# A change to a kernel

A Trainium2 kernel in Tile. Each change is traced through the code before it is run; then its result is given, and at the end why.

## The inputs

From the reference program:

~~~python
D_MODEL = 1024
BATCH = 1
SEQ = 256
DEPTH = 1
GRID_W = 64
CTX_LEN = 256
HGRN_HEADS = 4
HGRN_DK = 128
HGRN_DV = 128
HGRN_W = HGRN_HEADS * HGRN_DK
GLA_HEADS = 4
GLA_DK = 64
GLA_DV = 128
GLA_WK = GLA_HEADS * GLA_DK
GLA_WV = GLA_HEADS * GLA_DV
GLA_GATE_RANK = 16
GLA_GATE_NORMALIZER = 16.0
CHUNK = 64
IN_SIZES = (HGRN_W, HGRN_W, HGRN_W, HGRN_W, HGRN_W,
            GLA_WK, GLA_WK, GLA_WV, GLA_GATE_RANK, GLA_GATE_RANK, GLA_WV,
            D_MODEL, D_MODEL)
IN_DIM = sum(IN_SIZES)
N_EXPERTS = 32
TOP_K = 4
D_EXPERT = 1024
SWIGLU_LIMIT = 7.0
SWIGLU_ALPHA = 1.702
MOE_BLOCK = 256
NORM_EPS = 1e-6
kernel_name = "hybrid_hgrn2_gla_moe_prefix_dit"
_drawn_inputs = setup_inputs
def setup_inputs(seed: int = 0) -> dict:
    key = jax.random.key(seed)
    ks = jax.random.split(key, 27)
    nrm = lambda k, shape, s: jax.random.normal(k, shape, jnp.float32) * s
    gain = lambda k, shape: 1.0 + 0.02 * jax.random.normal(k, shape, jnp.float32)
    D, E, F = D_MODEL, N_EXPERTS, D_EXPERT
    return {
        "x": nrm(ks[0], (BATCH, SEQ, D), 1.0),
        "c": nrm(ks[1], (BATCH, D), 1.0),
        "ctx": nrm(ks[2], (BATCH, CTX_LEN, D), 1.0),
        "c_ctx": nrm(ks[3], (D,), 1.0),
        "w_ada": nrm(ks[4], (DEPTH, D, 6 * D), 0.5 * D ** -0.5),
        "b_ada": nrm(ks[5], (DEPTH, 6 * D), 0.01),
        "g_pre_mix": gain(ks[6], (DEPTH, D)),
        "g_post_mix": gain(ks[7], (DEPTH, D)),
        "g_pre_ffn": gain(ks[8], (DEPTH, D)),
        "g_post_ffn": gain(ks[9], (DEPTH, D)),
        "w_in": nrm(ks[10], (DEPTH, D, IN_DIM), D ** -0.5),
        "hgrn_lb": nrm(ks[11], (DEPTH + 1, 2, HGRN_W), 0.1),
        "hgrn_norm_w": gain(ks[12], (DEPTH, HGRN_DV)),
        "gla_gk_w2": nrm(ks[13], (DEPTH, 2, GLA_GATE_RANK, GLA_WK), GLA_GATE_RANK ** -0.5),
        "gla_gk_b": nrm(ks[14], (DEPTH, 2, GLA_WK), 0.1),
        "gla_norm_w": gain(ks[15], (DEPTH, GLA_DV)),
        "w_up_a": nrm(ks[16], (DEPTH, HGRN_W, D), HGRN_W ** -0.5),
        "w_up_b": nrm(ks[17], (DEPTH, GLA_WV, D), GLA_WV ** -0.5),
        "w_o": nrm(ks[18], (DEPTH, D, D), D ** -0.5),
        "w_router": nrm(ks[19], (DEPTH, D, E), D ** -0.5),
        "b_router": nrm(ks[20], (DEPTH, E), 0.01),
        "w_gate": nrm(ks[21], (DEPTH, E, D, F), D ** -0.5),
        "b_gate": nrm(ks[22], (DEPTH, E, F), 0.01),
        "w_up": nrm(ks[23], (DEPTH, E, D, F), D ** -0.5),
        "b_up": nrm(ks[24], (DEPTH, E, F), 0.01),
        "w_down": nrm(ks[25], (DEPTH, E, F, D), F ** -0.5),
        "b_down": nrm(ks[26], (DEPTH, E, D), 0.01),
    }
def setup_inputs(seed=0):
    import zlib
    import numpy as np
    out = dict(_drawn_inputs(seed))
    spreads = {}
    factors = {'g_post_mix': 4.354,
     'g_post_ffn': 8.0,
     'hgrn_norm_w': 7.767,
     'gla_norm_w': 4.674,
     'b_router': 2.9,
     'b_gate': 8.0,
     'b_up': 8.0,
     'b_down': 8.0}
    for name, (base, spread) in spreads.items():
        noise = np.random.default_rng([zlib.crc32(name.encode()), seed]).standard_normal(out[name].shape)
        drawn = base * np.exp(spread * noise) if base else spread * noise
        out[name] = __import__('jax').numpy.asarray(drawn.astype(out[name].dtype))
    for name, factor in factors.items():
        out[name] = (out[name] * factor).astype(out[name].dtype)
    return out
~~~

## The kernel

This version passes the check below. Parts that the changes do not touch are left out, as marked.

~~~python
from contextlib import ExitStack
import concourse.bass as bass
import concourse.tile as tile
from concourse import mybir
from concourse.masks import make_identity
from concourse._compat import with_exitstack
F32 = mybir.dt.float32
F32R = mybir.dt.float32r
I32 = mybir.dt.int32
BF16 = mybir.dt.bfloat16
U32 = mybir.dt.uint32
AF = mybir.ActivationFunctionType
ALU = mybir.AluOpType
AX = mybir.AxisListType
ENG = mybir.EngineType
PSUM = bass.MemoryType.PSUM
P = 128
D = 1024
KT = D // P
L = 256
T = 512
NB = T // P
EPS = 1e-6
NE = 32
SLOTS = 64
BASE = 32
NG = 2
UNIT = 2048
URGENT = 2000
RING_A = 4
RING_B = 8
RING_C = 4
RING_X = 2
RING_D = 3
REST = 12
ROWS_ACT = 4
BLOCKS = (0, 2, 1, 3)
C_ZB, C_IA, C_OGA, C_QB, C_VB, C_R, C_OGB, C_MGA, C_MGB = (
# ... lines 39 to 48 left out
):
    nc = tc.nc
    dbg = dbg or (lambda name, ap: None)
    def bcast_row(ap, n):
        return bass.AP(tensor=ap.tensor, offset=ap.offset, ap=[[0, P], [1, n]])
    def mm(o, a, b, start, stop):
        nc.tensor.matmul(o, lhsT=a, rhs=b, start=start, stop=stop, skip_group_check=True)
    def mm3(o, a, b, start, stop):
        mm(o, a[0], b[0], start, False)
        mm(o, a[0], b[1], False, False)
        mm(o, a[1], b[0], False, stop)
    def tr(o, i, n=P):
        nc.tensor.transpose(o, i, ident[:n, :n])
    const = ctx.enter_context(tc.tile_pool(name="const", bufs=1, side="left"))
    rings = [ctx.enter_context(tc.tile_pool(name="ring_a", bufs=RING_A, side="left"))]
    slots = [0] * RING_A
    scan_ctx = ExitStack()
    scan = scan_ctx.enter_context(tc.tile_pool(name="scan", bufs=1, side="left"))
    mix_ctx, mid_ctx = ExitStack(), ExitStack()
    mix = mix_ctx.enter_context(tc.tile_pool(name="mix", bufs=1, side="right"))
    mid = mid_ctx.enter_context(tc.tile_pool(name="mid", bufs=1, side="right"))
    ps_ctx = ExitStack()
    pb = ps_ctx.enter_context(tc.tile_pool(name="pb", bufs=3, space=PSUM))
    px = ps_ctx.enter_context(tc.tile_pool(name="px", bufs=2, space=PSUM))
    psc = ps_ctx.enter_context(tc.tile_pool(name="psc", bufs=1, space=PSUM))
    po = ps_ctx.enter_context(tc.tile_pool(name="po", bufs=2, space=PSUM))
# ... lines 75 to 77 left out
    def cols(key, w, c0, n=256):
        stream.append((key, w[:, c0:c0 + n].rearrange("(kt p) n -> p kt n", p=P)))
    def rows_(key, w, k0, n):
        stream.append((key, w[k0 * P:(k0 + n) * P, :].rearrange("(kt p) n -> p kt n", p=P)))
    def load_more():
        while at["load"] < min(at["done"] + len(slots), len(stream)):
            key, src = stream[at["load"]]
            pool = rings[slots[at["turn"] % len(slots)]]
            at["turn"] += 1
            t = pool.tile([P, UNIT], F32, name="wt")
            v = t.rearrange("p (k n) -> p k n", k=src.shape[1])
            nc.sync.dma_start(v, src)
            loaded[key] = v
            at["load"] += 1
    def ring(name, n):
        return ctx.enter_context(tc.tile_pool(name=name, bufs=n, side="left", reuse_waits="tile"))
    def grow(pool, n):
        rings.append(pool)
        slots[:] = [len(rings) - 1] * n + slots[at["turn"] % len(slots):] + slots[:at["turn"] % len(slots)]
        at["turn"] = 0
    def take(key, hold=False):
        assert stream[at["take"]][0] == key, (stream[at["take"]][0], key)
        if not hold:
            at["done"] = at["take"]
        load_more()
        at["take"] += 1
        return loaded.pop(key)
    def both(name, w, c0):
        for h in range(2):
            cols(f"{name}{h}", w, c0 + 256 * h)
    def ada_col(j, h):
        cols(f"ada{j}{h}", w_ada[0], 512 * j + 256 * h)
    later = [(j, h) for j in (6, 7, 8, 9, 4, 5, 10, 11) for h in range(2)]
    spread = {}
    def unit(name, h, w, c0, ada=0):
        cols(f"{name}{h}", w, c0 + 256 * h)
        spread[f"{name}{h}"] = [later.pop(0) for _ in range(min(ada, len(later)))]
        for j, i in spread[f"{name}{h}"]:
            ada_col(j, i)
# ... lines 117 to 130 left out
    def expert_units(nm, e):
        w = {"g": w_gate, "u": w_up, "d": w_down}[nm]
        for k in range(4):
            if nm == "d" and e == NE - 1:
                cols(f"{nm}{e}{k}", w[0, e], 256 * BLOCKS[k])
            else:
                rows_(f"{nm}{e}{k}", w[0, e], 2 * k, 2)
# ... lines 138 to 146 left out
    x_sb = mid.tile([P, 2, D], F32, name="v_a")
    ctx_sb = mid.tile([P, 2, D], F32, name="v_b")
# ... lines 149 to 151 left out
    rows = scan.tile([116, P], F32, name="rows")
# ... lines 153 to 158 left out
    ident = const.tile([P, P], F32, name="ident")
    make_identity(nc, ident)
    ones = scan.tile([P, P], F32, name="ones")
    nc.vector.memset(ones, 1.0)
    half = const.tile([P, 8], F32, name="half")
    nc.vector.memset(half, -0.5)
    mask_f = scan.tile([P, P], F32, name="mask_f")
    mask_b = scan.tile([P, P], F32, name="mask_b")
# ... lines 167 to 170 left out
    iota_s = const.tile([P, SLOTS], F32, name="iota_s")
    nc.gpsimd.iota(iota_s, pattern=[[1, SLOTS]], base=0, channel_multiplier=0,
                   allow_small_or_imprecise_dtypes=True)
    iota_e = iota_s[:, :NE]
    ones_h = const.tile([P, P], BF16, name="ones_h")
    nc.vector.memset(ones_h, 1.0)
    before_h = const.tile([P, P], BF16, name="before_h")
    nc.gpsimd.affine_select(out=before_h, in_=ones_h, pattern=[[1, P]], compare_op=ALU.is_ge, fill=0.0,
                            base=-1, channel_multiplier=-1)
    sel2 = const.tile([P, 2], F32, name="sel2")
# ... lines 181 to 183 left out
    rmask = scan.tile([P, T], F32, name="rmask")
    nc.vector.memset(rmask, 1.0)
    nc.vector.memset(rmask.rearrange("p (b t) -> p b t", t=P)[:, :, 0:1], 0.0)
    pm = [scan.tile([P, 4, P], F32, name=f"pm{d}") for d in range(2)]
    for d in range(2):
        nc.gpsimd.memset(pm[d], 0.0)
    def rsqrt_mean(dst, ss, n):
        nc.vector.tensor_scalar(dst, ss, 1.0 / n, EPS, op0=ALU.mult, op1=ALU.add)
        nc.gpsimd.tensor_tensor(dst, dst, half[:, :dst.shape[1]], op=ALU.pow)
    par_ps = px.tile([P, 4, P], F32, name="px")
    tr(par_ps[:, 0, 0:116], rows, 116)
    par = const.tile([P, 116], F32, name="par")
# ... lines 196 to 199 left out
    cst = scan.tile([P, KT, 32], F32, name="cst")
    nc.gpsimd.memset(cst, 0.0)
    csig = scan.tile([P, 16], F32, name="csig")
    nc.scalar.activation(csig, c_t, AF.Exp, scale=-1.0)
# ... lines 204 to 208 left out
    c_silu = const.tile([P, KT], F32, name="c_silu")
    nc.vector.tensor_copy(c_silu, cst[:, :, 0])
    one = const.tile([P, 1], F32, name="one")
    nc.vector.memset(one, 1.0)
    xn_t = [scan.tile([P, KT // 2, T], F32, name=nm) for nm in ("lf", "cum")]
    for i in range(4):
        src = (x_sb if i < 2 else ctx_sb)[:, i % 2]
        xn = scan.tile([P, D], F32, name=("kt20", "kt21", "qt0", "qt1")[i])
        ss = scan.tile([P, 1], F32, name="ss", bufs=4)
        nc.scalar.activation(scan.tile([P, D], F32, name=f"sp{i % 2}"), src, AF.Square, accum_out=ss)
        rs = scan.tile([P, 1], F32, name="rs", bufs=4)
        rsqrt_mean(rs, ss, D)
        nc.vector.tensor_scalar(xn, src, rs, None, op0=ALU.mult)
        for g in range(2):
            pt = px.tile([P, 4, P], F32, name="px")
# ... lines 224 to 230 left out
    mod = const.tile([P, 48, 2], F32, name="mod")
    def ada_rows(j, h):
        w = take(f"ada{j}{h}")
        ps = px.tile([P, 512], F32, name="px")
        for k in range(KT):
            g = 32 * (k % 4)
            mm(ps[g:g + 32, 0:256], cst[:, k, :], w[:, k, :], k < 4, k >= 4)
        ar = mix.tile([P, 256], F32, name="ar", bufs=2)
        nc.scalar.copy(ar, ps[:, 0:256])
        return ar
    def ada_cols(j, h):
        ar = ada_rows(j, h)
        pc = px.tile([P, 4, P], F32, name="px")
        for cc in range(2):
            mm(pc[:, cc, 0:2], ar[:, cc * P:(cc + 1) * P], sel2, True, True)
        s = slice(4 * j + 2 * h, 4 * j + 2 * h + 2)
        nc.vector.tensor_tensor(mod[:, s, :], pc[:, 0:2, 0:2], bada_t[:, s].unsqueeze(2).to_broadcast([P, 2, 2]),
                                op=ALU.add)
    def gate_gain(i):
        gc = const.tile([P, KT], F32, name="gc", bufs=2)
        nc.vector.tensor_mul(gc, mod[:, 16 + 24 * i:24 + 24 * i, 0], gains[:, i])
        return gc
    def gate_rows(gc, ps, dst, halves=(0, 1)):
        for g in halves:
            pg = ps()
            for k in range(4):
                mm(pg[:, k * P:(k + 1) * P], gc[:, 4 * g + k:4 * g + k + 1].to_broadcast([P, P]), ident, True, True)
            nc.scalar.copy(dst[:, g * 512:(g + 1) * 512], pg)
    unfinished = []
    def finish_ada():
        while unfinished:
            j, h, part = unfinished.pop(0)
            pc = px.tile([P, 4, P], F32, name="px")
            for cc in range(2):
                mm(pc[:, 0, cc:cc + 1], part[:, cc * P:(cc + 1) * P], one, True, True)
            s = slice(4 * j + 2 * h, 4 * j + 2 * h + 2)
            nc.vector.tensor_add(mod[:, s, 0], pc[:, 0, 0:2], bada_t[:, s])
    def between(key):
        finish_ada()
        for j, h in spread[key]:
            w = take(f"ada{j}{h}")
            part = mix.tile([P, 256], F32, name="ar", bufs=2)
            nc.vector.tensor_scalar(part, w[:, 0], c_silu[:, 0:1], None, op0=ALU.mult)
            for k in range(1, KT):
                nc.vector.scalar_tensor_tensor(part, w[:, k], c_silu[:, k:k + 1], part, op0=ALU.mult, op1=ALU.add)
            unfinished.append((j, h, part))
    def split(src):
        kk, n = src.shape[1:]
        pairs = []
        with tc.high_priority(offset=URGENT):
            for k0 in range(0, kk, kk // 2):
                hi, lo = (mix.tile([P, kk // 2, n], F32R, name=nm, bufs=3) for nm in ("whi", "wlo"))
                s = src[:, k0:k0 + kk // 2]
                nc.scalar.copy(hi, s)
                nc.vector.tensor_sub(lo, s, hi.bitcast(F32))
                pairs += [(hi[:, k], lo[:, k]) for k in range(kk // 2)]
        return pairs
    a1 = scan.tile([P, KT, 2], F32, name="a1")
    h_hi = [(mix, mid)[s].tile([P, KT, L], F32R, name=f"h_hi{s}") for s in range(2)]
    h_lo = [(mix, mid)[s].tile([P, KT, L], F32R, name=f"h_lo{s}") for s in range(2)]
    acc_z = [pb.tile([P, 512], F32, name="pb") for _ in range(3)] + [psc.tile([P, 512], F32, name="psc")]
    acc_q = [po.tile([P, 512], F32, name="po") for _ in range(2)]
    def ada_next(i):
        for j in (i // 2, 2 + i // 2):
            ada_cols(j, i % 2)
# ... lines 296 to 321 left out
    lmax = scan.tile([P, 8], F32, name="lmax")
    nc.vector.tensor_max(lmax, lbv[:, 0], lbv[:, 1])
    lexp = scan.tile([P, 2, 8], F32, name="lexp")
    nc.vector.tensor_sub(lexp, lbv, lmax.unsqueeze(1).to_broadcast([P, 2, 8]))
    nc.scalar.activation(lexp, lexp, AF.Exp)
    lsum = scan.tile([P, 8], F32, name="lsum")
    nc.vector.tensor_add(lsum, lexp[:, 0], lexp[:, 1])
    nc.vector.reciprocal(lsum, lsum)
    lb = scan.tile([P, 8], F32, name="lb")
    oml = scan.tile([P, 8], F32, name="oml")
    nc.vector.tensor_mul(lb, lexp[:, 0], lsum)
    nc.vector.tensor_scalar(oml, lb, -1.0, 1.0, op0=ALU.mult, op1=ALU.add)
    def proj_t(key, both_streams, evac):
        w = split(take(key))
        n = 2 if both_streams else 1
        for m in range(2):
            ps = pb.tile([P, 512], F32, name="pb")
# ... lines 339 to 346 left out
    def proj_m(key, ntok, evac):
        w = split(take(key))
        for t in range(ntok):
            ps = pb.tile([P, 512], F32, name="pb")
            o = ps[:, :256]
            s = slice((t % 2) * P, (t % 2 + 1) * P)
            for k in range(KT):
                mm3(o, (h_hi[t // 2][:, k, s], h_lo[t // 2][:, k, s]), w[k], k == 0, k == KT - 1)
            with tc.high_priority(offset=URGENT):
                evac(t, o)
        between(key)
    def decays(d, lf, n, kt, kk, q_t, esc, kscale):
        cum = scan.tile([P, 4, T], F32, name="cum")
# ... lines 360 to 368 left out
        tot = scan.tile([P, 4, NB], F32, name="tot")[:, :n]
        ref = scan.tile([P, 4, NB], F32, name="ref")[:, :n]
        wx = scan.tile([P, 3, n], F32, name="wx")
# ... lines 372 to 394 left out
        qt = scan.tile([P, n, L], F32, name=f"qt{d}" if n == 4 else "qt2")
        nc.scalar.activation(qt, cum[:, :n, 0:L], AF.Exp, scale=-esc)
        nc.scalar.activation(cum[:, :n], cum[:, :n], AF.Exp, scale=esc)
        ws = scan.tile([P, 3, n], F32, name=f"ws{n}{d}")
        nc.scalar.activation(ws, wx, AF.Exp, scale=esc)
# ... lines 400 to 408 left out
        qz = scan.tile([P, 2, 2, L], F32, name=("q_a", "qz1")[d])
# ... lines 410 to 414 left out
    q_a = scan.tile([P, 4, L], F32, name="q_a")
    br_a = []
    for d in range(2):
        sp = scan.tile([P, 4, T], F32, name=f"sp{d}")
        lf = scan.tile([P, 4, T], F32, name="lf")
        def evac_z(g, o):
            nc.scalar.activation(sp[:, g], o, AF.Sigmoid, scale=-1.0)
            nc.scalar.activation(lf[:, g], o, AF.Sigmoid)
# ... lines 423 to 436 left out
    v_a = mid.tile([P, NB, 512], F32, name="v_a")
    for h in range(2):
        proj_m(f"ia{h}", NB, lambda t, o: nc.scalar.copy(v_a[:, t, h * 256:(h + 1) * 256], o))
    def states(br, n, v):
        gw = 4 // n
        m = P // gw
        res = []
        for d in range(2):
            kt, _, ws = br[d]
            first, second = (0, 1) if d == 0 else (1, 0)
            def keys_t(b):
                pt = px.tile([P, 4, P], F32, name="px")
                for g in range(n):
                    tr(pt[:, g], kt[:, g, b * P:(b + 1) * P])
                ks = scan.tile([P, 4, P], F32, name="ks", bufs=2)
                nc.scalar.copy(ks[:, :n], pt[:, :n])
                return ks
            def outer(blocks):
                kss = [keys_t(b) for b in blocks]
                p_ = px.tile([P, 4, P], F32, name="px")
                for g in range(n):
                    for i, b in enumerate(blocks):
                        for hh in range(gw):
                            hs = slice(m * hh, m * hh + m)
                            h = g * gw + hh
                            mm(p_[hs, g, :], kss[i][:, g, hs], v[:, b, h * P:(h + 1) * P],
                               i == 0, i == len(blocks) - 1)
                return p_[:, :n]
            def wb(i):
                return ws[:, i].unsqueeze(2).to_broadcast([P, n, P])
            sc_ = outer((2, 3))
            s1 = scan.tile([P, n, P], F32, name=f"s1{d}")
            s2 = scan.tile([P, n, P], F32, name=f"s2{d}")
# ... lines 470 to 472 left out
            t_ = scan.tile([P, n, P], F32, name="ks", bufs=2)
# ... lines 474 to 477 left out
    def outputs(br, n, v, st, b):
        gw = 4 // n
        o = po.tile([P, 4, P], F32, name="po")
        ts_ = slice(b * P, (b + 1) * P)
        for d in range(2):
            kt, qt, _ = br[d]
            sc_ = psc.tile([P, 4, P], F32, name="psc")
# ... lines 485 to 495 left out
    def gates(nm, nw):
        g_ = mid.tile([P, 2, 512], F32, name="og")
        nwb = scan.tile([P, P], F32, name="nw", bufs=2)
        nc.scalar.dma_start(nwb, bcast_row(nw[0], P))
        for h in range(2):
            def evac(t, o):
                s = g_[:, t, h * 256:(h + 1) * 256]
                nc.scalar.activation(s, o, AF.Sigmoid)
                nc.vector.tensor_mul(s, s, o)
                s = s.rearrange("p (h v) -> p h v", v=P)
                nc.gpsimd.tensor_tensor(s, s, nwb.unsqueeze(1).to_broadcast([P, 2, P]), op=ALU.mult)
            proj_m(f"{nm}{h}", 2, evac)
        return g_
    def readout(hl, o, b, gate):
        sq = scan.tile([P, 4, P], F32, name="ks", bufs=2)
        nc.scalar.activation(sq, o, AF.Square)
        ss = scan.tile([P, 4], F32, name="ss4", bufs=2)
        nc.vector.tensor_reduce(ss, sq, axis=AX.X, op=ALU.add)
        rs = scan.tile([P, 4], F32, name="rs4", bufs=2)
        rsqrt_mean(rs, ss, P)
        y = scan.tile([P, 4, P], F32, name="ks", bufs=2)
        nc.vector.tensor_tensor(y, o, rs.unsqueeze(2).to_broadcast([P, 4, P]), op=ALU.mult)
        nc.vector.tensor_tensor(y, y, gate[:, b].rearrange("p (h v) -> p h v", v=P), op=ALU.mult)
        pt = px.tile([P, 4, P], F32, name="px")
# ... lines 520 to 525 left out
    q_b = scan.tile([P, 2, L], F32, name="q_b")
    k_b = scan.tile([P, 2, T], F32, name="k_b")
    proj_t("qkb0", False, lambda m, o: nc.scalar.activation(q_b[:, m], o, AF.Copy, scale=0.125))
    proj_t("qkb1", True, lambda m, o: nc.scalar.copy(k_b[:, m], o))
    w_r = scan.tile([P, KT * 32], F32, name="w_r").rearrange("p (k n) -> p k n", k=KT)
    nc.scalar.dma_start(w_r, w_in[0, :, C_R:C_R + 32].rearrange("(kt p) n -> p kt n", p=P))
    w2 = scan.tile([P, 512], F32, name="w2").rearrange("p (d n) -> p d n", d=2)
# ... lines 533 to 536 left out
    ps = pb.tile([P, 512], F32, name="pb")
# ... lines 538 to 544 left out
    r_t = scan.tile([P, T], F32, name="r_t")
    nc.scalar.copy(r_t, ps)
    br_b = []
    for d in range(2):
        al = scan.tile([P, 4, T], F32, name="lf")
        ab = scan.tile([P, 4, T], F32, name="cum")
        for g in range(2):
            ps = pb.tile([P, 512], F32, name="pb")
# ... lines 553 to 558 left out
        kt2 = scan.tile([P, 2, T], F32, name=f"kt2{d}")
        br_b.append(decays(d, al, 2, kt2, k_b, q_b, 1.0 / 16.0, None))
    v_b = mid.tile([P, NB, 512], F32, name="v_b")
# ... lines 562 to 564 left out
    y_a = mid.tile([P, 2, 4, L], F32R, name="h_hi1")
# ... lines 566 to 570 left out
    y_b = mid.tile([P, 2, 4, L], F32R, name="h_lo1")
# ... lines 572 to 575 left out
    late = ctx.enter_context(tc.tile_pool(name="late", bufs=1, side="left"))
    ring_x = ring("ring_x", RING_X)
    scratch, x_again = (ring_x.tile([P, UNIT], F32, name="wt") for _ in range(RING_X))
# ... lines 579 to 584 left out
    cb = late.tile([P, NE], F32, name="cb")
    nc.scalar.dma_start(cb, bcast_row(b_router[0], NE))
    brows = []
    for bsrc in (b_gate, b_up):
        brow = mix.tile([P, 2, P], F32, name="ar", bufs=2)
# ... lines 590 to 592 left out
    for nm, brow in zip(("bg", "bu"), brows):
        bt = late.tile([P, 256], F32, name=nm)
        pt = px.tile([P, 4, P], F32, name="px")
# ... lines 596 to 599 left out
    def merge_gate(nm, name):
        dst = mid.tile([P, KT, L], F32, name=name)
        for n in range(2):
            for h in range(2):
                def evac(m, o):
                    nc.scalar.activation(dst[:, 4 * n + 2 * h + m], o, AF.Sigmoid)
                proj_t(f"{nm}{n}{h}", False, evac)
        return dst
    mga = merge_gate("mga", "v_a")
    mgb = merge_gate("mgb", "v_b")
    a2 = late.tile([P, KT], F32, name="a2")
    nc.vector.scalar_tensor_tensor(a2, mod[:, 32:40, 0], 1.0, gffn_t, op0=ALU.add, op1=ALU.mult)
    sh2 = mod[:, 24:32, 0]
    gt1 = scratch[:, :D]
    gate_rows(gate_gain(0), lambda: pb.tile([P, 512], F32, name="pb"), gt1)
    pl = psc.tile([P, 4, P], F32, name="psc")
# ... lines 616 to 618 left out
    nc.vector.tensor_tensor(wr, wr, a2.unsqueeze(2).to_broadcast([P, KT, NE]), op=ALU.mult)
    def logits(pl, src, n):
        pt = px.tile([P, 2, 2, P], F32, name="px")
        for k in range(2):
            for t in range(2):
                tr(pt[:, k, t], src[:, t, (2 * n + k) * P:(2 * n + k + 1) * P])
        tt = mix.tile([P, 2, 2, P], F32, name="tt")
        nc.scalar.copy(tt[:, 0], pt[:, 0])
        nc.vector.tensor_copy(tt[:, 1], pt[:, 1])
        for k in range(2):
            for t in range(2):
                mm(pl[:, t, :NE], tt[:, k, t], wr[:, 2 * n + k], n + k + t == 0, n + k + t == 5)
    pl = psc.tile([P, 4, P], F32, name="psc")
    for n in range(4):
        logits(pl, x1, n)
    sx = late.tile([P, 2], F32, name="sx")
    for t in range(2):
        sq = mix.tile([P, D], F32, name="whi", bufs=3)
        nc.scalar.activation(sq, x1[:, t], AF.Square, accum_out=sx[:, t:t + 1])
    lgx = late.tile([P, 2, NE], F32, name="lgx")
    nc.vector.tensor_copy(lgx, pl[:, 0:2, :NE])
    m_hi = mix.tile([P, KT, L], F32R, name="h_hi0")
    m_lo = mix.tile([P, KT, L], F32R, name="h_lo0")
    for i, (mg, y) in enumerate(((mga, y_a), (mgb, y_b))):
        for n in range(2):
            w = split(take(f"up{'ab'[i]}{n}"))
            for m in range(4):
                ps = pb.tile([P, 512], F32, name="pb")
# ... lines 647 to 659 left out
    mo = xn2 = late.tile([P, 2, D], F32, name="xn2")
    sums = late.tile([P, 3, 2, 4], F32, name="sums")
    pl = psc.tile([P, 4, P], F32, name="psc")
    for n in range(4):
        w = split(take(f"wo{n}"))
        nn = slice(n * 256, (n + 1) * 256)
        for t in range(2):
            ps = pb.tile([P, 512], F32, name="pb")
# ... lines 668 to 671 left out
            with tc.high_priority(offset=URGENT):
                nc.vector.tensor_mul(mo[:, t, nn], o, gt1[:, nn])
                sq = mix.tile([P, 256], F32, name="ar", bufs=2)
                nc.scalar.activation(sq, o, AF.Square, accum_out=sums[:, 0, t, n:n + 1])
                sq = mix.tile([P, 256], F32, name="ar", bufs=2)
                nc.scalar.activation(sq, mo[:, t, nn], AF.Square, accum_out=sums[:, 1, t, n:n + 1])
                sq = mix.tile([P, 256], F32, name="ar", bufs=2)
                nc.vector.scalar_tensor_tensor(sq, mo[:, t, nn], 1.0, x1[:, t, nn], op0=ALU.mult, op1=ALU.mult,
                                               accum_out=sums[:, 2, t, n:n + 1])
            if n and t == 0:
                logits(pl, mo, n - 1)
    logits(pl, mo, 3)
    ssum = late.tile([P, 3, 2], F32, name="ssum")
    nc.vector.tensor_reduce(ssum, sums, axis=AX.X, op=ALU.add)
    rs = const.tile([P, 2], F32, name="rs2", bufs=2)
    rsqrt_mean(rs, ssum[:, 0], D)
    rs2 = const.tile([P, 2], F32, name="rs2", bufs=2)
# ... lines 689 to 696 left out
    lg = late.tile([P, 2, NE], F32, name="lg")
# ... lines 698 to 702 left out
    top = late.tile([P, 2, 8], F32, name="top")
    idx = mix.tile([P, 2, 8], U32, name="idx")
# ... lines 705 to 707 left out
    idf = mix.tile([P, 2, 4], F32, name="idf")
    nc.vector.tensor_copy(idf, idx[:, :, 0:4])
    hit = late.tile([P, 4 * SLOTS], F32, name="s_first").rearrange("p (k e) -> p k e", k=8)
# ... lines 711 to 713 left out
    sel = late.tile([P, 2, NE], BF16, name="sel")
    with nc.allow_low_precision("zeros and ones"):
        nc.vector.tensor_reduce(sel, hit.rearrange("p (t k) e -> p t e k", k=4), axis=AX.X, op=ALU.add)
    pp = psc.tile([P, 4, P], F32, name="psc")
    mm(pp[:, 0, :NE], before_h, sel[:, 0], True, True)
    mm(pp[:, 1, :NE], ones_h, sel[:, 0], True, False)
    mm(pp[:, 1, :NE], before_h, sel[:, 1], False, True)
    mm(pp[:, 2, :NE], ones_h, sel[:, 0], True, False)
    mm(pp[:, 2, :NE], ones_h, sel[:, 1], False, True)
    pos = late.tile([P, 2, NE], F32, name="pos")
    nc.vector.scalar_tensor_tensor(pos, pp[:, 0:2, :NE], 1000.0, sel, op0=ALU.add, op1=ALU.mult)
    nc.vector.tensor_scalar(pos, pos, -1000.0, None, op0=ALU.add)
    s_first = late.tile([P, 4 * SLOTS], F32, name="s_first")[:, :2 * NG * BASE].rearrange("p (t e s) -> p t e s", t=2, e=NG)
    for t in range(2):
        nc.vector.tensor_tensor(s_first[:, t], iota_s[:, :BASE].unsqueeze(1).to_broadcast([P, NG, BASE]),
                                pos[:, t, 0:NG].unsqueeze(2).to_broadcast([P, NG, BASE]), op=ALU.is_equal)
    n_tok = late.tile([1, NE], F32, name="n_tok")
    nc.vector.tensor_copy(n_tok, pp[0:1, 2, :NE])
    dbg("pos", pos)
    ps_ctx.close()
    mix_ctx.close()
    ctx.enter_context(tc.manual_schedule())
    moe = ctx.enter_context(tc.tile_pool(name="moe", bufs=1, side="right"))
    qa = ctx.enter_context(tc.tile_pool(name="qa", bufs=1, space=PSUM))
    q_ = ctx.enter_context(tc.tile_pool(name="q_", bufs=1, space=PSUM))
    qx = ctx.enter_context(tc.tile_pool(name="qx", bufs=1, space=PSUM))
    qt_ = ctx.enter_context(tc.tile_pool(name="qt_", bufs=1, space=PSUM))
# ... lines 741 to 743 left out
    acc = [[qa.tile([P, 512], F32, name=f"acc{t}{q}") for q in range(2)] for t in range(2)]
    def first(e):
        return SLOTS if e == NE - 1 else BASE
    def one_hot(e0, n, ns):
        s = moe.tile([P, 2 * SLOTS], F32, name="oh", bufs=2)[:, :2 * n * ns]
        s = s.rearrange("p (t n s) -> p t n s", t=2, n=n)
        for t in range(2):
            nc.vector.tensor_tensor(s[:, t], iota_s[:, :ns].unsqueeze(1).to_broadcast([P, n, ns]),
                                    pos[:, t, e0:e0 + n].unsqueeze(2).to_broadcast([P, n, ns]), op=ALU.is_equal)
        return s
    def one_hot_more(e, off):
        for t in range(2):
            nc.vector.tensor_scalar(s_more[:, t], iota_s, float(off), pos[:, t, e:e + 1], op0=ALU.add,
                                    op1=ALU.is_equal)
    def bank(turn=True):
        at["bank"] ^= turn
        return q_.tile([P, 512], F32, name=f"q{int(at['bank'])}")
    def gather(xt, s, r, pg):
        n, ns = s.shape[2:]
        pg = pg[:, :4 * n * ns].rearrange("p (k n s) -> p k n s", k=4, n=n)
        for j in range(4):
            k = 4 * r + j
            for t in range(2):
                mm(pg[:, j], xn2[:, t, k * P:(k + 1) * P], s[:, t], t == 0, t == 1)
        for j in range(4):
            k = 4 * r + j
            nc.scalar.activation(xt[:, k], pg[:, j], AF.Identity, scale=a2[:, k:k + 1], bias=sh2[:, k:k + 1])
    have = {}
    def held(key):
        if key not in have:
            have[key] = take(key, hold=True)
        return have[key]
    def values(ap, lo, hi, more_engines=()):
        return {en: nc.values_load(ap, engines=(en,), min_val=lo, max_val=hi,
                                   skip_runtime_bounds_check_because="made of comparisons")
                for en in (ENG.PE, ENG.Activation, ENG.DVE) + more_engines}
    def released():
        at["done"] = at["take"]
        load_more()
    def products(ps, x_, nm, e, ns, wts, between=None):
        n = D * ns // P
        if wts is not held:
# ... lines 786 to 800 left out
        for j in range(4):
# ... lines 802 to 805 left out
            if j == 1 and between:
                between()
    def hidden(i, x_, ns, e, wts, dst, tag="", between=None):
        ps = bank(not tag)
        products(ps, x_, "gu"[i], e, ns, wts, between)
        dst = dst()[:, :D * ns // P]
        nc.scalar.copy(dst, ps[:, :D * ns // P])
        return dst
    def turned(v, i, e):
        c = v.shape[1] // P
        q = KT // c
        pt = qt_.tile([P, 4, P], F32, name="qt_")[:, :c]
        for cc in range(c):
            tr(pt[:, cc], v[:, cc * P:(cc + 1) * P])
        b = bias_t[i].rearrange("p (e q c) -> p e c q", q=q, c=c)[:, e]
        nc.vector.tensor_tensor(v.rearrange("p (c q s) -> p c q s", c=c, q=q),
                                pt.rearrange("p c (q s) -> p c q s", q=q),
                                b.unsqueeze(3).to_broadcast([P, c, q, P // q]), op=ALU.add)
    def short(dt=F32):
        return moe.tile([P, 512], dt, name="short")
    def y_more(dt=F32):
        return moe.tile([P, 512], dt, name="y_more")
    def gate(g, e):
        turned(g, 0, e)
        nc.vector.tensor_scalar(g, g, 7.0, None, op0=ALU.min)
        sg = short()[:, :g.shape[1]]
        nc.scalar.activation(sg, g, AF.Sigmoid, scale=1.702)
        nc.vector.tensor_mul(g, g, sg)
    def up(dst, u, g, e):
        turned(u, 1, e)
        nc.vector.tensor_scalar(u, u, 7.0, -7.0, op0=ALU.min, op1=ALU.max)
        nc.vector.scalar_tensor_tensor(dst, u, 1.0, g, op0=ALU.add, op1=ALU.mult)
    def turn_slots(s, e):
        ns = s.shape[2]
        pt = qx.tile([P, 512], F32, name="qx").rearrange("p (k s) -> p k s", k=4)
        for t in range(2):
            for q in range(P // ns):
                mm(pt[q * ns:(q + 1) * ns, t], s[:, t], ident, True, True)
        for t in range(2):
            for q in range(P // ns):
                mm(pt[q * ns:(q + 1) * ns, 2, 0:1], s[:, t], wgt[:, t, e:e + 1], t == 0, t == 1)
        return pt
    def slots_first(s, e):
        pt = turn_slots(s, e)
        st = moe.tile([P, 2, P], F32R, name="st")
        nc.scalar.copy(st, pt[:, 0:2])
        ws = moe.tile([P, 1], F32, name="ws")
        nc.vector.tensor_copy(ws, pt[:, 2, 0:1])
        return st, ws
    def down(act, e, wts, ws, dst, between=None):
        n = act.shape[1]
        py = bank(bool(between))
        a = act.rearrange("p (c q s) -> p c q s", c=n // P, q=D // n)
        products(py, lambda k: a[:, k % (n // P), k // (n // P)], "d", e, P * n // D, wts, between)
        hi, lo = dst()
        ws = ws()
        nc.scalar.activation(hi, py, AF.Copy, scale=ws[:, 0:1])
        nc.vector.scalar_tensor_tensor(lo, py, ws[:, 0:1], hi.bitcast(F32), op0=ALU.mult, op1=ALU.subtract)
        return [hi, lo]
    def new_y():
        y = moe.tile([P, 2, 512], F32R, name="y")
        return y[:, 0], y[:, 1]
    def scatter(ys, st):
        for t in range(2):
            for y in ys:
                for q in range(2):
                    r = slice(q * SLOTS, (q + 1) * SLOTS)
                    mm(acc[t][q], st[r, t], y[r], False, True)
    g_more = [moe.tile([P, 512], F32, name=f"g_more{i}") for i in range(2)]
    x_more = moe.tile([P, KT * SLOTS], F32, name="x_more")
    s_more = moe.tile([P, 2, SLOTS], F32, name="s_more")
    st_more = moe.tile([P, 2, P], F32R, name="st_more")
    ws_more = moe.tile([P, 1], F32, name="ws_more")
    def blocks(v, ns):
        return v[:, :KT * ns].rearrange("p (c q s) -> p c q s", q=P // ns, s=ns)
    def gather_rows(s, pg):
        ns = s.shape[2]
        n = D * ns // P
        for t in range(2):
            for j in range(P // ns):
                mm(pg[j * ns:(j + 1) * ns, :n], s[:, t], xn2[:, t, j * n:(j + 1) * n], t == 0, t == 1)
        rows = short()[:, :n]
        nc.scalar.copy(rows, pg[:, :n])
        return rows
    def turn_rows(rows, v):
        c, q, ns = v.shape[1:]
        pt = qt_.tile([P, 4, P], F32, name="qt_")[:, :c]
        for cc in range(c):
            tr(pt[:, cc], rows[:, cc * P:(cc + 1) * P])
        a, b = (z.rearrange("p (q c) -> p c q", q=q).unsqueeze(3).to_broadcast([P, c, q, ns]) for z in (a2, sh2))
        nc.vector.tensor_tensor(v, pt.rearrange("p c (q s) -> p c q s", q=q), a, op=ALU.mult)
        nc.vector.tensor_tensor(v, v, b, op=ALU.add)
    def slots_more(s, e, st, ws):
        pt = turn_slots(s, e)
        nc.scalar.copy(st, pt[:, 0:2])
        nc.vector.tensor_copy(ws, pt[:, 2, 0:1])
    def step_more(step, e, s, g, wts, st, ws):
        ns = s.shape[2]
        v = blocks(x_more, ns)
        def x_(k):
            return v[:, k % v.shape[1], k // v.shape[1]]
        if step == 0:
            turn_rows(gather_rows(s, bank(False)), v)
            gate(hidden(0, x_, ns, e, wts, lambda: g, "o"), e)
        elif step == 1:
            slots_more(s, e, st, ws)
            up(g, hidden(1, x_, ns, e, wts, short, "o"), g, e)
        else:
            scatter(down(g, e, wts, lambda: ws, lambda: (short(F32R), y_more(F32R))), st)
    def overflow(x_, *steps):
        e = x_.e
        for arm in tc.Switch(x_.tiles, 3, hint=f"o{e}{steps[0]}"):
            if arm:
                ns = SLOTS // 2 * arm
                for step in steps:
                    step_more(step, e, s_more[:, :, :ns], g_more[e % 2][:, :D * ns // P], held, st_more, ws_more)
    def all_the_rest(g):
        v = values(rest, 0, 1, (ENG.Pool,))
        src = dict(g=w_gate, u=w_up, d=w_down)
        buf = moe.tile([P, 2, 512], F32, name="y").rearrange("p a n -> p (a n)")
        def again(ps, x_, nm, e):
            for k in range(KT):
                nc.gpsimd.dma_start(buf, src[nm][0, e, k * P:(k + 1) * P, :])
                for q in range(2):
                    mm(ps[q * SLOTS:(q + 1) * SLOTS], x_(k), buf[:, q * 512:(q + 1) * 512], k == 0, k == KT - 1)
        st, ws = moe.tile([P, 2, P], F32R, name="st"), moe.tile([P, 1], F32, name="ws")
        for arm in tc.Switch(v, 2):
            if arm == 0:
                continue
            for e in range(NE):
                for off in range(first(e) + SLOTS, L, SLOTS):
                    one_hot_more(e, off)
                    for step in range(3):
                        step_more(step, e, s_more, g, again, st, ws)
    s4, xt4 = s_first, moe.tile([P, KT, NG, BASE], F32, name="xt", bufs=2)
    for r in range(2):
        gather(xt4, s4, r, qx.tile([P, 512], F32, name="qx") if r else bank(False))
    bd = moe.tile([P, 2, 512], F32, name="y")[:NE]
    for h in range(2):
        nc.scalar.dma_start(bd[:, h], b_down[0, :, h * 512:(h + 1) * 512])
    more = late.tile([1, NE], I32, name="more")
    more_f = late.tile([1, 2, NE], F32, name="more_f")
    rest = late.tile([1, 1], I32, name="rest")
    nc.vector.tensor_scalar(n_tok[:, NE - 1:], n_tok[:, NE - 1:], float(first(0) - first(NE - 1)), None, op0=ALU.add)
    for i, n in enumerate((BASE, BASE + SLOTS // 2)):
        nc.vector.tensor_scalar(more_f[:, i], n_tok, float(n), None, op0=ALU.is_gt)
    nc.vector.tensor_add(more, more_f[:, 0], more_f[:, 1])
    nc.vector.tensor_scalar(more_f[:, 0], n_tok, float(BASE + SLOTS), None, op0=ALU.is_gt)
    nc.vector.tensor_reduce(rest, more_f[:, 0], axis=AX.X, op=ALU.max)
    rs2_inv = const.tile([P, 2], F32, name="rs2_inv")
    nc.vector.reciprocal(rs2_inv, rs2)
    gain_ffn = gate_gain(1)
    wgt = late.tile([P, 2, NE], F32, name="wgt")
    wsum = late.tile([P, 2], F32, name="wsum")
# ... lines 960 to 964 left out
    nc.vector.tensor_tensor(wgt, wgt, wsum.unsqueeze(2).to_broadcast([P, 2, NE]), op=ALU.mult)
    dbg("wgt", wgt)
    wt_t = y_more()[:NE, 0:2 * P].rearrange("p (t n) -> p t n", t=2)
    def turn_weights():
        pt = qt_.tile([P, 4, P], F32, name="qt_")
        for t in range(2):
            tr(pt[:NE, t], wgt[:, t])
        nc.vector.tensor_copy(wt_t, pt[:NE, 0:2])
    def start_acc():
        for t in range(2):
            for h in range(2):
                mm(acc[t][h], wt_t[:, t], bd[:, h], True, True)
    def expect(x_, step):
        if x_:
            tc.switch_hint(x_.tiles, 3, label=f"o{x_.e}{step}")
    class Expert:
        pass
    def new(name):
        return lambda: moe.tile([P, D * BASE // P], F32, name=name)
    def spare():
        assert at["load"] == len(stream)
        t = rings[slots[at["turn"] % len(slots)]].tile([P, UNIT], F32, name="wt")
        at["turn"] += 1
        return t
    last = xt_last = None
    for e in range(NE):
        cur = Expert()
        cur.e = e
        i = e % NG
        if i == 0 and e:
            s4, xt4 = ahead
        if e < NE - 1:
            cur.s, xt = s4[:, :, i], xt4[:, :, i]
        else:
            cur.s, xt = s_last[:, :, 0], xt_last
        def x_(k, xt=xt):
            return xt[:, k] if xt is not xt_last else xt[:, k % 4, k // 4]
        cur.tiles = values(more[0:1, e:e + 1], 0, 2)
        def before_gate():
            expect(cur, 0)
            if last:
                up(last.u, last.u, last.g, last.e)
            else:
                turn_weights()
            one_hot_more(e, first(e))
        cur.g = hidden(0, x_, first(e), e, held, new("g") if e < NE - 1 else lambda: g_last, between=before_gate)
        def after_gate():
            expect(last, 2)
            last.st, last.ws = slots_first(last.s, last.e)
            gate(cur.g, cur.e)
        def after_down():
            expect(cur, 1)
            if last:
                scatter(last.y, last.st)
            else:
                gate(cur.g, cur.e)
            if e + NG - i < NE:
                if i == 0:
                    ahead.append(moe.tile([P, KT, NG, BASE], F32, name="xt", bufs=2)[:, :, :ahead[0].shape[2]])
                gather(ahead[1], ahead[0], i, qx.tile([P, 512], F32, name="qx"))
            elif i == 0:
                ahead.append(gather_rows(s_last[:, :, 0], qx.tile([P, 512], F32, name="qx")))
            if not last:
                start_acc()
        if e == NE - 1:
            break
        overflow(cur, 0)
        released()
        if last:
            last.y = down(last.u, last.e, held, lambda: last.ws, new_y, between=after_gate)
            overflow(last, 2)
            released()
        if i == 0 and e + NG < NE:
            ahead = [one_hot(e + NG, min(NG, NE - 1 - e - NG), BASE)]
        if e == NE - 2:
            s_last = one_hot(NE - 1, 1, SLOTS)
            last_t = spare()
            gt2, g_last = last_t[:, :D], last_t[:, D:D + 512]
            xt_last = blocks(last_t[:, D + 512:], SLOTS)
        cur.u = hidden(1, x_, first(e), e, held, new("u"), between=after_down)
        if e == NE - 2:
            turn_rows(ahead[-1], xt_last)
        overflow(cur, 1)
        released()
        if e == REST:
            all_the_rest(g_more[1 - e % 2])
        last = cur
    st = late.tile([P, 4 * SLOTS], F32, name="s_first").rearrange("p (t n) -> p t n", t=2)
    ws = const.tile([P, 1], F32, name="ws")
    def after_last_gate():
        after_gate()
        pt = turn_slots(cur.s, e)
        nc.scalar.copy(st, pt[:, 0:2])
        nc.vector.tensor_copy(ws, pt[:, 2, 0:1])
        gate_rows(gain_ffn, lambda: qx.tile([P, 512], F32, name="qx"), gt2, (0,))
    cur.u = hidden(1, x_, first(e), e, held, lambda: moe.tile([P, 512], F32, name="xt", bufs=2), between=after_last_gate)
    def after_up():
        up(cur.u, cur.u, cur.g, cur.e)
        gate_rows(gain_ffn, lambda: qx.tile([P, 512], F32, name="qx"), gt2, (1,))
    last.y = down(last.u, last.e, held, lambda: last.ws, new_y, between=after_up)
    w = [held(f"d{e}{n}") for n in range(4)]
    overflow(last, 2)
    overflow(cur, 0, 1, 2)
    x1 = xn2
    for t in range(2):
        nc.gpsimd.tensor_scalar(x1[:, t], xn2[:, t], rs2_inv[:, t:t + 1], None, op0=ALU.mult)
    ss = const.tile([P, 2, 4], F32, name="ss4")
    rs = const.tile([P, 2], F32, name="rs2", bufs=2)
    res = spare().rearrange("p (t n) -> p t n", t=2)
    a = cur.u.rearrange("p (c q s) -> p c q s", c=4, q=2)
    def add_last(n, y):
        nn = slice(256 * n, 256 * (n + 1))
        sums = [acc[t][n // 2][:, 256 * (n % 2):256 * (n % 2 + 1)] for t in range(2)]
        for t in range(2):
            mm(sums[t], st[:, t], y, False, True)
        sg = short()
        for t in range(2):
            sq = sg[:, 256 * t:256 * (t + 1)]
            nc.scalar.activation(sq, sums[t], AF.Square, accum_out=ss[:, t, n:n + 1])
            nc.vector.tensor_mul(res[:, 1 - t, nn], sums[1 - t], gt2[:, nn])
    ys = y_more()
    before = None
# ... lines 1087 to 1097 left out
        before = n, y
# ... lines 1099 to 1107 left out
_INS = ["x", "c", "ctx", "c_ctx", "w_ada", "b_ada", "g_pre_mix", "g_post_mix", "g_pre_ffn", "g_post_ffn",
        "w_in", "hgrn_lb", "hgrn_norm_w", "gla_gk_w2", "gla_gk_b", "gla_norm_w", "w_up_a", "w_up_b", "w_o",
        "w_router", "b_router", "w_gate", "b_gate", "w_up", "b_up", "w_down", "b_down"]
def kernel(**inputs):
# ... lines 1112 to 1118 left out
    for name in _INS:
        a = _np.ascontiguousarray(inputs[name])
        arrays[f"in_{name}_dram"] = a
        args.append(nc.dram_tensor(f"in_{name}_dram", a.shape, _mybir.dt.from_np(a.dtype),
                                   kind="ExternalInput").ap())
    args.append(nc.dram_tensor("out_0_dram", (1, 256, 1024), _mybir.dt.float32, kind="ExternalOutput").ap())
# ... lines 1125 to 1129 left out
~~~

## The check

Each version is built for the chip and then run in the instruction-level simulator with its race detector on. The run must end, and the outputs must be finite and agree with the reference within bounds. A version can fail by a data race, a semaphore race, a deadlock, NaN or inf, wrong values, a read of memory that it has not written, or a refusal by the build. The simulator fills memory that was never written with NaN and refuses most reads of bytes that still belong to an earlier tile. Tile gives a tile its slot at its first write; tiles of one tag take their slots in the order in which the code first writes them, while other ready work may be reordered; a deadlock over slots is found when the kernel is built.

## Change 1, to the kernel above

~~~diff
--- before.py
+++ after.py
@@ -24,7 +24,6 @@
 NE = 32
 SLOTS = 64
 BASE = 32
-NG = 2
 UNIT = 2048
 URGENT = 2000
 RING_A = 4
@@ -33,6 +32,7 @@
 RING_X = 2
 RING_D = 3
 REST = 12
+WARM = 15
 ROWS_ACT = 4
 BLOCKS = (0, 2, 1, 3)
 C_ZB, C_IA, C_OGA, C_QB, C_VB, C_R, C_OGB, C_MGA, C_MGB = (
@@ -681,6 +681,9 @@
             if n and t == 0:
                 logits(pl, mo, n - 1)
     logits(pl, mo, 3)
+    warm_to = px.tile([P, 512], F32, name="px")
+    for _ in range(WARM):
+        mm(warm_to, ones_h, sq.bitcast(BF16), True, True)
     ssum = late.tile([P, 3, 2], F32, name="ssum")
     nc.vector.tensor_reduce(ssum, sums, axis=AX.X, op=ALU.add)
     rs = const.tile([P, 2], F32, name="rs2", bufs=2)
@@ -723,10 +726,9 @@
     pos = late.tile([P, 2, NE], F32, name="pos")
     nc.vector.scalar_tensor_tensor(pos, pp[:, 0:2, :NE], 1000.0, sel, op0=ALU.add, op1=ALU.mult)
     nc.vector.tensor_scalar(pos, pos, -1000.0, None, op0=ALU.add)
-    s_first = late.tile([P, 4 * SLOTS], F32, name="s_first")[:, :2 * NG * BASE].rearrange("p (t e s) -> p t e s", t=2, e=NG)
+    s_first = late.tile([P, 4 * SLOTS], F32, name="s_first")[:, :2 * BASE].rearrange("p (t s) -> p t s", t=2)
     for t in range(2):
-        nc.vector.tensor_tensor(s_first[:, t], iota_s[:, :BASE].unsqueeze(1).to_broadcast([P, NG, BASE]),
-                                pos[:, t, 0:NG].unsqueeze(2).to_broadcast([P, NG, BASE]), op=ALU.is_equal)
+        nc.vector.tensor_scalar(s_first[:, t], iota_s[:, :BASE], pos[:, t, 0:1], None, op0=ALU.is_equal)
     n_tok = late.tile([1, NE], F32, name="n_tok")
     nc.vector.tensor_copy(n_tok, pp[0:1, 2, :NE])
     dbg("pos", pos)
@@ -744,12 +746,10 @@
     acc = [[qa.tile([P, 512], F32, name=f"acc{t}{q}") for q in range(2)] for t in range(2)]
     def first(e):
         return SLOTS if e == NE - 1 else BASE
-    def one_hot(e0, n, ns):
-        s = moe.tile([P, 2 * SLOTS], F32, name="oh", bufs=2)[:, :2 * n * ns]
-        s = s.rearrange("p (t n s) -> p t n s", t=2, n=n)
-        for t in range(2):
-            nc.vector.tensor_tensor(s[:, t], iota_s[:, :ns].unsqueeze(1).to_broadcast([P, n, ns]),
-                                    pos[:, t, e0:e0 + n].unsqueeze(2).to_broadcast([P, n, ns]), op=ALU.is_equal)
+    def one_hot(e):
+        s = moe.tile([P, 2 * SLOTS], F32, name="oh", bufs=2)[:, :2 * first(e)].rearrange("p (t s) -> p t s", t=2)
+        for t in range(2):
+            nc.vector.tensor_scalar(s[:, t], iota_s[:, :first(e)], pos[:, t, e:e + 1], None, op0=ALU.is_equal)
         return s
     def one_hot_more(e, off):
         for t in range(2):
@@ -758,17 +758,11 @@
     def bank(turn=True):
         at["bank"] ^= turn
         return q_.tile([P, 512], F32, name=f"q{int(at['bank'])}")
-    def gather(xt, s, r, pg):
-        n, ns = s.shape[2:]
-        pg = pg[:, :4 * n * ns].rearrange("p (k n s) -> p k n s", k=4, n=n)
-        for j in range(4):
-            k = 4 * r + j
-            for t in range(2):
-                mm(pg[:, j], xn2[:, t, k * P:(k + 1) * P], s[:, t], t == 0, t == 1)
-        for j in range(4):
-            k = 4 * r + j
-            nc.scalar.activation(xt[:, k], pg[:, j], AF.Identity, scale=a2[:, k:k + 1], bias=sh2[:, k:k + 1])
     have = {}
+    def warm(n):
+        to = qx.tile([P, 512], F32, name="qx")
+        for _ in range(n):
+            mm(to, ones_h, ones_h.unsqueeze(1).to_broadcast([P, 4, P]), True, True)
     def held(key):
         if key not in have:
             have[key] = take(key, hold=True)
@@ -895,6 +889,7 @@
         a, b = (z.rearrange("p (q c) -> p c q", q=q).unsqueeze(3).to_broadcast([P, c, q, ns]) for z in (a2, sh2))
         nc.vector.tensor_tensor(v, pt.rearrange("p c (q s) -> p c q s", q=q), a, op=ALU.mult)
         nc.vector.tensor_tensor(v, v, b, op=ALU.add)
+        return v
     def slots_more(s, e, st, ws):
         pt = turn_slots(s, e)
         nc.scalar.copy(st, pt[:, 0:2])
@@ -937,9 +932,11 @@
                     one_hot_more(e, off)
                     for step in range(3):
                         step_more(step, e, s_more, g, again, st, ws)
-    s4, xt4 = s_first, moe.tile([P, KT, NG, BASE], F32, name="xt", bufs=2)
-    for r in range(2):
-        gather(xt4, s4, r, qx.tile([P, 512], F32, name="qx") if r else bank(False))
+    def new_xt():
+        return moe.tile([P, KT * BASE], F32, name="xt", bufs=2)
+    ahead = [s_first, gather_rows(s_first, bank(False))]
+    warm(WARM // 3)
+    ahead.append(turn_rows(ahead[1], blocks(new_xt(), BASE)))
     bd = moe.tile([P, 2, 512], F32, name="y")[:NE]
     for h in range(2):
         nc.scalar.dma_start(bd[:, h], b_down[0, :, h * 512:(h + 1) * 512])
@@ -986,19 +983,13 @@
         t = rings[slots[at["turn"] % len(slots)]].tile([P, UNIT], F32, name="wt")
         at["turn"] += 1
         return t
-    last = xt_last = None
+    last = None
     for e in range(NE):
         cur = Expert()
         cur.e = e
-        i = e % NG
-        if i == 0 and e:
-            s4, xt4 = ahead
-        if e < NE - 1:
-            cur.s, xt = s4[:, :, i], xt4[:, :, i]
-        else:
-            cur.s, xt = s_last[:, :, 0], xt_last
+        cur.s, _, xt = ahead
         def x_(k, xt=xt):
-            return xt[:, k] if xt is not xt_last else xt[:, k % 4, k // 4]
+            return xt[:, k % xt.shape[1], k // xt.shape[1]]
         cur.tiles = values(more[0:1, e:e + 1], 0, 2)
         def before_gate():
             expect(cur, 0)
@@ -1018,12 +1009,8 @@
                 scatter(last.y, last.st)
             else:
                 gate(cur.g, cur.e)
-            if e + NG - i < NE:
-                if i == 0:
-                    ahead.append(moe.tile([P, KT, NG, BASE], F32, name="xt", bufs=2)[:, :, :ahead[0].shape[2]])
-                gather(ahead[1], ahead[0], i, qx.tile([P, 512], F32, name="qx"))
-            elif i == 0:
-                ahead.append(gather_rows(s_last[:, :, 0], qx.tile([P, 512], F32, name="qx")))
+            if e < NE - 1:
+                ahead.append(gather_rows(ahead[0], qx.tile([P, 512], F32, name="qx")))
             if not last:
                 start_acc()
         if e == NE - 1:
@@ -1034,16 +1021,13 @@
             last.y = down(last.u, last.e, held, lambda: last.ws, new_y, between=after_gate)
             overflow(last, 2)
             released()
-        if i == 0 and e + NG < NE:
-            ahead = [one_hot(e + NG, min(NG, NE - 1 - e - NG), BASE)]
+        ahead = [one_hot(e + 1)]
+        xt = new_xt()
         if e == NE - 2:
-            s_last = one_hot(NE - 1, 1, SLOTS)
             last_t = spare()
-            gt2, g_last = last_t[:, :D], last_t[:, D:D + 512]
-            xt_last = blocks(last_t[:, D + 512:], SLOTS)
+            gt2, g_last, xt = last_t[:, :D], last_t[:, D:D + 512], last_t[:, D + 512:]
         cur.u = hidden(1, x_, first(e), e, held, new("u"), between=after_down)
-        if e == NE - 2:
-            turn_rows(ahead[-1], xt_last)
+        ahead.append(turn_rows(ahead[1], blocks(xt, first(e + 1))))
         overflow(cur, 1)
         released()
         if e == REST:
@@ -1057,7 +1041,9 @@
         nc.scalar.copy(st, pt[:, 0:2])
         nc.vector.tensor_copy(ws, pt[:, 2, 0:1])
         gate_rows(gain_ffn, lambda: qx.tile([P, 512], F32, name="qx"), gt2, (0,))
-    cur.u = hidden(1, x_, first(e), e, held, lambda: moe.tile([P, 512], F32, name="xt", bufs=2), between=after_last_gate)
+    res = spare().rearrange("p (t n) -> p t n", t=2)
+    u_last = spare()
+    cur.u = hidden(1, x_, first(e), e, held, lambda: u_last, between=after_last_gate)
     def after_up():
         up(cur.u, cur.u, cur.g, cur.e)
         gate_rows(gain_ffn, lambda: qx.tile([P, 512], F32, name="qx"), gt2, (1,))
@@ -1070,7 +1056,6 @@
         nc.gpsimd.tensor_scalar(x1[:, t], xn2[:, t], rs2_inv[:, t:t + 1], None, op0=ALU.mult)
     ss = const.tile([P, 2, 4], F32, name="ss4")
     rs = const.tile([P, 2], F32, name="rs2", bufs=2)
-    res = spare().rearrange("p (t n) -> p t n", t=2)
     a = cur.u.rearrange("p (c q s) -> p c q s", c=4, q=2)
     def add_last(n, y):
         nn = slice(256 * n, 256 * (n + 1))
~~~

### Trace

1. The hunks, in order.
- Constants: `NG` goes and `WARM = 15` comes.
- After `logits(pl, mo, 3)`: a `px` tile `warm_to` receives 15 bf16 matmuls reading `ones_h` and `sq.bitcast(BF16)`.
- `s_first` narrows to 64 columns, viewed [P,2,32], built by `tensor_scalar`.
- `one_hot(e)` replaces the grouped form (tag `oh`, 2 slots). `gather` goes, and `warm(n)` writes a `qx` bank.
- `turn_rows` returns `v`. `new_xt` makes `xt` tiles of 256 floats, 2 slots.
- The prologue runs `gather_rows`, `warm(5)` and `turn_rows`.
- In the loop, `ahead` is a three-item list made anew for each expert.
- `res` moves before the last hidden product, and `u_last = spare()` replaces an `xt` tile.

2. Shapes for ordinary experts. `s_first` is [P,2,32], so `gather_rows` takes ns=32, n=256 and four j. Each j writes 32 partitions, `pg[j*32:(j+1)*32, :256]`, with start at t=0 and accumulation at t=1. Could the start at j=1 clear j=0's bits? The Trainium skill's PSUM page says that a clear covers the bank only over the quadrants written. Each j owns one quadrant, so the four groups stay apart.

3. Index mapping. `rows[j*32+s, cc*128+p]` holds feature j*256+cc*128+p, which is k = 2j+cc. `blocks(new_xt(), 32)` has c=2, q=4, and `tr` puts rows at `pt[p, cc, j*32+s]`. The reader uses `xt[:, k % 2, k // 2]`, giving cc and j. For k=0, 3, 7 this gives (0,0), (1,1), (1,3), all correct. `a2` and `sh2` are viewed "(q c) -> c q", the same k. For the last expert ns=64, c=4, q=2, and k=7 gives (3,1), with feature j*512+cc*128, again k=4j+cc. Correct.

4. The last input. `last_t[:, D + 512:]` is 2048-1536=512 columns, and `blocks(xt, 64)` needs 8*64=512. `one_hot(31)` takes 2*64 columns of a 128-column tile. Both fit. The `new_xt()` made at e=30 is replaced before any write, so by the slot rule it takes no slot.

5. Closure names. `x_` binds `xt=xt` at definition, so the later `xt = new_xt()` does not alter the input of `hidden(1, x_, ...)`. `ahead = [one_hot(e + 1)]` comes before `hidden`, whose `after_down` appends rows. Then `turn_rows(ahead[1], ...)` supplies the third item. At e=31, `cur.s, _, xt = ahead` unpacks three, and the break comes before another list is begun. `e < NE - 1` therefore holds for every `after_down` call that runs.

6. Slots of `oh`. e=0 writes s1 in slot 0 and e=1 writes s2 in slot 1. e=2 writes s3 in slot 0 after `slots_first(last.s, ...)` in `after_gate` has read s1. At e=30, s31 replaces s29, already read in that trip's `down`. At the end s30 and s31 are both live, using both slots. No cycle here.

7. Slots of `xt` and `short`. At e=0, xt1 is written while xt0 holds the other slot; xt2 at e=1 can reuse xt0's, whose readers all precede it. `short` holds gathered rows from `after_down` until `turn_rows`. At e=0 `gate` uses `short` before `gather_rows` does, and `overflow(cur, 1)` takes it only after `turn_rows`. With last set, `gate` ran earlier in `down`. In the prologue nothing asks for `short` between gather and turn. Closed by program order.

8. The banks. `gather_rows(s_first, bank(False))` uses a q bank, and `warm` uses the `qx` bank, with no reader afterwards. `ones_h` was set to 1.0 in `const`, so these products are finite (128). The moving operand is broadcast to 4*128=512 columns, one fp32 bank. Later `qx` users start with True, so the leftovers cannot be added.

9. Spare slots. Could `u_last` land on a weight unit not yet consumed? At e=30 `spare` asserts that all loads are issued. After d29 the remaining units are u30, g31, u31, d30 and d31, 20 in all, so the cycle has at least 20 slots. The first spare replaces unit S-N, and `u_last` and `res`, in the order of their first writes, S-N+1 and S-N+2. With N=20 these are u30 units 0, 1, 2, and with more slots they are earlier ones. `last_t` is first written by `turn_rows` after u30's hidden product. `u_last` is first written in the e=31 hidden product, after `overflow(cur, 1)` of e=30 too. No live unit is overwritten. The width 2048 covers the 512 columns that `hidden` slices, and `a` gives s=64.

10. Space. `xt` shrinks from 2 KiB to 1 KiB per slot. No SBUF tag is added, and the PSUM pools keep their tags. Nothing grows.

11. New vector operands. `pos[:, t, e:e + 1]` is a [P,1] fp32 pointer scalar in SBUF, starting on the same partition as `iota_s`. `one_hot_more` has the same form. `pos` is written before `s_first` reads it. Legal, and the values equal the old comparison.

12. The first warm block. Which `sq` is read? `logits` has no `sq`, so it is the one from n=3, t=1: `nc.vector.scalar_tensor_tensor(sq, mo[:, t, nn], 1.0, x1[:, t, nn], ...)`, an fp32 product in an `ar` slot. It is written, and no later printed `ar` tile comes before the warm matmuls. Neither unwritten memory nor a stale tile is read. The bitcast view has 512 bf16 columns, matching `warm_to`.

13. What do those columns hold? Each fp32 word yields its high half (a truncated value) and its low half, 16 bits of mantissa read as sign, exponent and fraction. `mo` is `o*gt1` rounded to fp32 and `x1` is a full fp32 stream, so the product's low bits are effectively arbitrary. A bf16 whose eight exponent bits are all ones is NaN or inf, about 1 in 256. There are 128*256 = 32768 low halves, hence about 128 such patterns. A low-half column has 128 entries, so about 1-(255/256)^128, or 40 percent, of 256 columns contain one.

14. `mm(warm_to, ones_h, sq.bitcast(BF16), True, True)` sums each column over 128 partitions. A NaN makes the whole output column NaN. So about a hundred columns of `warm_to` become non-finite, on any schedule. Finite patterns near 2^127 may overflow too.

15. Does it reach the output? `warm_to` has no reader. The printed later matmuls into that memory begin with start True and overwrite, as `start_acc` does. The output itself would stay finite. The non-finite values are nevertheless produced by an executed instruction on the way. Whether the simulator objects to a NaN in an unread bank is not shown; the Trainium skill does not say.

16. Weighing. Indexing, slots, spares and bank starts all close. The one certain abnormality is the reinterpretation of fp32 low halves as bf16, putting NaN into PSUM before routing ends. The forecast is that the run stops at the first warm matmul for a non-finite value. The remaining doubt is that only outputs may be examined for finiteness, in which case the version would pass.

Verdict before the run: it produces NaN or inf (chance of passing: 46 in 100).

### Result

The version produced NaN or inf.

~~~text
NonfiniteError: ar_3950 has 123 nan elements, 0.18768310546875%
~~~

## Trying a fix

Step 13 found it. The message's 123 nan elements are 0.18768310546875% of 128*512 = 65536 bf16 values: `ar_3950`, the `sq` view, near the predicted 128 non-finite low halves. The refusal names that operand. Reading `sq` as fp32 against `ident` keeps the block's place after the product.

~~~diff
--- before.py
+++ after.py
@@ -684,5 +684,5 @@
     warm_to = px.tile([P, 512], F32, name="px")
     for _ in range(WARM):
-        mm(warm_to, ones_h, sq.bitcast(BF16), True, True)
+        mm(warm_to[:, :256], ident, sq, True, True)
     ssum = late.tile([P, 3, 2], F32, name="ssum")
     nc.vector.tensor_reduce(ssum, sums, axis=AX.X, op=ALU.add)
~~~

Each fp32 word of `sq` is a finite product, and `ident` is finite fp32, so operands and sums stay finite. The 15 matmuls write 256 columns of the unread bank and still wait for the last product. The build had already accepted the rest; what remains is a fault in the code after the first warm matmul that the early stop hid. The shapes, index mapping and closure names traced in steps 2 to 5 make that unlikely. Chance of passing: 87 in 100.

The patched version passed the check.

The run confirms that with `sq` read as fp32 the whole version ends finite and within bounds; the patched version was not run on a chip. The patch cures the fault: no mantissa half is read as a bf16 number any more. It gives up the bf16 form and half the columns of the warm matmuls, 256 instead of 512. The second block, `warm(n)`, reads `ones_h`, already bf16, and needs no mending.

## Why change 1 failed

The deciding rule comes from the message: the checker rejects non-finite elements in an operand that a matmul reads, even when the result has no reader. A bitcast converts nothing, so the finiteness of the fp32 product says nothing about its lower halves.

Before the change these `ar` squares and products were scratch outputs, kept only for their `accum_out` sums, and nothing read them as bf16.

On a chip the output would likely be unharmed (not run): nothing reads `warm_to`, and the Trainium skill's PSUM page says that a starting matmul overwrites.

The trace in hindsight. The forecast was right, and step 13 decided it. Steps 14 and 16 follow the NaN into `warm_to` and PSUM; the message places the objection one stage earlier, in the operand. The result settles the doubt in step 16: not only the outputs are examined. It leaves open step 15's question whether a NaN in an unread bank would be refused, since the run stopped at the operand. The index mapping in step 3 and the `oh` and `xt` slots in steps 6 and 7 rest on lines that the patched version keeps, and its passing run bears them out in the simulator. Step 9 is wrong for N=20: at e=30 `turn_rows` writes `last_t` before `overflow(cur, 1)`, whose arms read u30 again through `held`, so u30 unit 0 would still be live. The printed ring sizes 4, 8, 4, 2 and 3 make 21 slots, if the left-out lines put all of them into the cycle; `last_t` then replaces a unit of d29, which is already released.

To carry over. When a matmul reads an fp32 tile through `bitcast(BF16)`, check the lower half of every word as a bf16 number: about one in 256 arbitrary halves is NaN or inf, and this checker rejects such an operand even if the product is never read.
